# A change to a kernel

A Trainium2 kernel in raw Bass. Each change is traced through the code before it is run; then its result is given, and at the end why.

## The inputs

From the reference program:

~~~python
D_MODEL = 1024
BATCH = 1
SEQ = 256
DEPTH = 2
N_MIXERS = 2
N_MLA_LAYERS = (DEPTH + 1) // 2
N_SB_LAYERS = DEPTH // 2
BLOCK_Q = 128
EPS = 1e-6
MLA_HEADS = 8
MLA_Q_LORA = 384
MLA_KV_LORA = 256
MLA_NOPE = 128
MLA_ROPE = 64
MLA_V = 128
ROPE_THETA = 10000.0
POS_OFFSET_MAX = 4096
SB_HEADS = 8
SB_HEAD_DIM = D_MODEL // SB_HEADS
MEM_LEN = 256
MEM_HEADS = 4
MEM_HEAD_DIM = 128
D_FF = 4 * D_MODEL
NEG_BIG = -1e30
N_A_LAYERS = DEPTH // 2
N_B_LAYERS = DEPTH - N_A_LAYERS
ALPHA = (2.0 * DEPTH) ** 0.25
BETA = (8.0 * DEPTH) ** -0.25
LN_EPS = 1e-5
NEG_INF = -1e30
RET_HEADS = 4
RET_QK_DIM = D_MODEL // RET_HEADS
RET_V_DIM = 2 * D_MODEL // RET_HEADS
RET_CHUNK = 128
RET_IN = 2 * RET_HEADS * RET_QK_DIM + 2 * RET_HEADS * RET_V_DIM
NSA_HEADS = 16
NSA_GROUPS = 4
NSA_REP = NSA_HEADS // NSA_GROUPS
NSA_HEAD_DIM = D_MODEL // NSA_HEADS
N_BRANCH = 3
CMP_STRIDE = 16
CMP_LEN = 2 * CMP_STRIDE
CMP_HIDDEN = 256
SLC_BLOCK = 64
SLC_TOPK = 16
WINDOW = 512
Q_BLOCK = 128
def setup_inputs(seed=0):
    out = dict(first_inputs(seed))
    for name, value in second_inputs(seed + 1).items():
        if name != "x":
            out[name + "_2"] = value
    return out
def setup_inputs(seed=0):
    import zlib
    import numpy as np
    out = dict(_drawn_inputs(seed))
    spreads = {}
    factors = {'norm_mix': 3.725,
     'norm_cross': 8.0,
     'norm_mem': 7.554,
     'mla_g_q': 8.0,
     'mla_g_kv': 5.909,
     'ada_b_2': 3.32,
     'kv_ada_b_2': 29.213,
     'cmp_pe_2': 8.0,
     'cmp_b1_2': 62.566}
    for name, (base, spread) in spreads.items():
        noise = np.random.default_rng([zlib.crc32(name.encode()), seed]).standard_normal(out[name].shape)
        drawn = base * np.exp(spread * noise) if base else spread * noise
        out[name] = jnp.asarray(drawn.astype(out[name].dtype))
    for name, factor in factors.items():
        out[name] = (out[name] * factor).astype(out[name].dtype)
    return out
~~~

## The kernel

This version passes the check below. Parts that the changes do not touch are left out, as marked.

~~~python
import concourse.bass as bass
import numpy as np
from concourse import mybir
from contextlib import ExitStack
F32 = mybir.dt.float32
F32R = mybir.dt.float32r
I32 = mybir.dt.int32
U32 = mybir.dt.uint32
ALU = mybir.AluOpType
ACT = mybir.ActivationFunctionType
AX_X = mybir.AxisListType.X
P = 128
D = 1024
C = D // P
T = 256
TB = T // P
MEM = 256
D_FF = 4 * D
FF = D_FF // P
# ... lines 20 to 22 left out
SB_H, XA_H, HD = 8, 4, 128
# ... lines 24 to 40 left out
RING = 4
HOT = 4
# ... lines 43 to 50 left out
BANKS = 4
# ... lines 52 to 55 left out
    for name, count in (("setup", 0), ("mla", 24), ("cross0", 4), ("mlp0", 16), ("sb", 8),
                        ("cross1", 4), ("mlp1", 16), ("retention", 8), ("gates", 8), ("route0", 18),
                        ("weigh0", LOTS), ("nsa", 19), ("route1", 18), ("weigh1", LOTS)):
# ... lines 59 to 61 left out
UNITS = first_units()
# ... lines 63 to 65 left out
    for name, count in (("mla", C), ("cross_kv0", C), ("cross0", 4), ("mlp0", FF), ("sb_values", C), ("sb", C), ("cross_kv1", C), ("cross1", 4), ("mlp1", FF),
                        ("values", 2 * C), ("retention", 2 * C), ("experts0", P), ("compression", 4), ("nsa", C), ("experts1", P)):
# ... lines 68 to 72 left out
EVENT = {"cross0": 0, "mlp0": 1, "sb": 2, "cross1": 3, "mlp1": 4, "values": 5}
def shape_constants():
# ... lines 75 to 91 left out
    keep = np.concatenate([eye, iota, np.ones((P, P), f), np.zeros((P, P), f), causal,
# ... lines 93 to 122 left out
def build(nc, I, out):
    with ExitStack() as ctx:
# ... lines 125 to 133 left out
        tile_ring = sb("tile_ring", [P, RING, D])
        w_high = sb("w_high", [P, 2, D], F32R)
        w_low = sb("w_low", [P, 2, D], F32R)
        x_high = sb("x_high", [P, C, T], F32R)
        x_low = sb("x_low", [P, C, T], F32R)
        keep = sb("keep", [P, I["keep_const"].shape[1]])
# ... lines 140 to 173 left out
        ps = ctx.enter_context(nc.psum_tensor("ps", [P, 8, 512], F32))
        at = 0
# ... lines 176 to 179 left out
        ident, iota, ones, zeros = const(P), const(P), const(P), const(P)
# ... lines 181 to 298 left out
        unit_done = sem("unit_done")
        unit_taken = sem("unit_taken")
# ... lines 301 to 337 left out
        h_ready = sem("h_ready")
        x_rounded = sem("x_rounded")
        x_split = sem("x_split")
# ... lines 341 to 370 left out
        tile_loaded = [sem(f"tile_loaded{s}") for s in range(RING)]
        tile_used = sem("tile_used")
# ... lines 373 to 375 left out
        sums_turned = sem("sums_turned")
        high_ready = sem("high_ready")
        low_ready = sem("low_ready")
# ... lines 379 to 409 left out
        def _(sp):
# ... lines 411 to 414 left out
            def panels(count, issue, free):
                n0 = issued.n
# ... lines 417 to 431 left out
            def by_unit(per_panel=1):
                u0 = units.n
# ... lines 434 to 451 left out
            def stream_tiles(count, issue, free=None):
                n0 = split.n
# ... lines 454 to 466 left out
            def row_tiles(w, count, free=None):
                v = w.rearrange("(i p) d -> i p d", p=P)
                stream_tiles(count, lambda i, s: sp.dma_start(tile_ring[:, s, :], v[i]).then_inc(tile_loaded[s], 16), free)
            def weighed_rows(l):
                n0, w0 = split.n, l * P
                split.up(P)
                v = I["peer_v_2"][l].rearrange("(i p) d -> i p d", p=P)
                def tile(j, k, begun=True):
                    if begun or k >= RING:
                        sp.wait_ge(low_ready, j * (2 * RING) + (n0 + k - RING + 1))
                    else:
                        sp.wait_ge(*tile_freed[k])
                    sp.dma_start(tile_ring[:, k % RING, :], v[j * (2 * RING) + k]).then_inc(tile_loaded[k % RING], 16)
# ... lines 480 to 508 left out
            def column_tiles(w, n_units, col=0):
                v = w.rearrange("(c p) n -> p c n", p=P)
                def issue(i, s):
                    sp.dma_start(tile_ring[:, s, :].rearrange("p (c n) -> p c n", n=P),
                                 v[:, :, bass.ds(i * P + col, P)]).then_inc(tile_loaded[s], 16)
# ... lines 514 to 524 left out
            sp.dma_start(keep[:, :], I["keep_const"]).then_inc(const_loaded, 16)
# ... lines 526 to 675 left out
        def _(pe):
# ... lines 677 to 679 left out
            split, lifts, earlies, cuts = Count(), Count(), Count(), Count()
# ... lines 681 to 686 left out
            def open_unit():
                u = units.n
                units.up()
                if u >= BANKS:
                    pe.wait_ge(unit_taken, u - BANKS + 1)
                return u
            def all_taken():
                pe.wait_ge(unit_taken, units.n)
            def wait_operand():
                pe.wait_ge(operand_ready, operands.up())
            def stream(count, body):
                if count >= 2 * RING and count % RING == 0:
                    s0, u0 = panels.n, units.n
                    with pe.Fori(0, count // RING) as j:
                        for k in range(RING):
                            s = (s0 + k) % RING
                            pe.wait_ge(loaded[s], j * 16 + 16 * (loads[s] + 1))
                            pe.wait_ge(unit_taken, j * RING + (u0 + k - BANKS + 1))
                            body(s, u0 + k).then_inc(unit_done, 1)
# ... lines 706 to 736 left out
                    for c in chunks:
                        if len(parts) == 1 and (c - chunks[0]) % 2 == 0:
                            wait_operand()
                        mm = nc.tensor.matmul(ps[:, 7, a * T:(a + 1) * T], ones, sq[:, c, :],
                                              start=c == chunks[0], stop=c == chunks[-1])
                mm.then_inc(stats_done, 1)
            def sum_over(src, chunks):
# ... lines 744 to 754 stand in the diff
                pe.wait_ge(*low)
# ... lines 756 to 774 stand in the diff
                with pe.Fori(1 if early else 0, count // BANKS) as j:
                    four_units(j)
                split.up(2 * count)
                units.up(count)
            def late_squares(to=7):
                for b in range(C // 2):
                    pe.wait_ge(h_squared, earlies.n * (C // 2) + b + 1)
                    for c in (2 * b, 2 * b + 1):
                        mm = nc.tensor.matmul(ps[:, to, 0:T], ones, sq[:, c, :], start=c == 0, stop=c == C - 1)
                mm.then_inc(stats_done, 1)
            def value_rows(first_bank, chunk_ready=None, beside=None, x_parts=(x_high, x_low)):
                xh, xl = x_parts
                for k in range(C):
                    pe.wait_ge(high_ready, split.n + k + 1)
                    if chunk_ready:
                        pe.wait_ge(*chunk_ready(k))
                    for i, (x, w) in enumerate(((xh, w_high), (xl, w_high), (xh, w_low))):
                        if i == 2:
                            pe.wait_ge(low_ready, split.n + k + 1)
                        for b in range(TB):
                            for half in range(2):
                                mm = nc.tensor.matmul(ps[:, first_bank + 2 * b + half, :], x[:, k, b * P:(b + 1) * P],
                                                      w[:, k % 2, half * 512:(half + 1) * 512], start=k == 0 and i == 0,
                                                      stop=True, skip_group_check=True)
# ... lines 799 to 802 left out
            def split_token_rows(count, begun=False, freed=False):
                n0, r0 = split.n, cuts.n
                def tiles(j, opening=False):
                    for k in range(RING):
                        at = j * RING + (n0 + k + 1)
                        pe.wait_ge(high_ready, at)
                        pe.wait_ge(x_cut, j * RING + (r0 + k + 1))
                        xh, xl = x_high[:, k, :], x_low[:, k, :]
                        if begun and opening and k == 0:
                            xh, xl = first_chunk[:, 0, :], first_chunk[:, 1, :]
                        for i, (x, w) in enumerate(((xh, w_high), (xl, w_high), (xh, w_low))):
                            if i == 2:
                                pe.wait_ge(low_ready, at)
                            for b in range(TB):
                                for half in range(2):
# ... lines 818 to 821 left out
                                    mm = nc.tensor.matmul(ps[:, 4 + 2 * b + half, :], x[:, b * P:(b + 1) * P],
                                                          w[:, k % 2, half * 512:(half + 1) * 512],
                                                          start=opening and k == 0 and i == 0, stop=True, skip_group_check=True)
# ... lines 825 to 840 left out
            def masked(dst):
                return nc.tensor.matmul(dst, ident_r[:, :], causal_r, start=False, stop=True, skip_group_check=True)
# ... lines 843 to 904 left out
            def weigh_causal(v):
                def body(k, pT, dst):
                    nc.tensor.matmul(dst[:, 0:T], v(k, 0), pT[:, 0:T], start=True, stop=True)
                    return nc.tensor.matmul(dst[:, P:T], v(k, 1), pT[:, T:T + P], start=False, stop=True,
                                            skip_group_check=True)
# ... lines 910 to 978 left out
            def mla_scores(p, *dst):
                for b, (lo, hi) in enumerate(CAUSAL_SPANS):
                    blk_q = slice(b * P, (b + 1) * P)
                    for e in range(2):
                        nc.tensor.matmul(dst[e][:, lo:hi], QT[:, 2 * p + e, blk_q], KT[:, 2 * p + e, 0:hi - lo],
                                         start=True, stop=False, skip_group_check=True)
                    for e in range(2):
                        half = slice(ROPE * e, ROPE * e + ROPE)
                        nc.tensor.matmul(dst[e][:, lo:hi], qpe[half, p, blk_q], kpe[half, 0:hi - lo],
                                         start=False, stop=True, skip_group_check=True)
# ... lines 989 to 991 left out
            def mla_weigh(p, *pT):
                for e in range(2):
                    cols = slice((2 * p + e) * HD, (2 * p + e + 1) * HD)
                    nc.tensor.matmul(ps[:, 7, e * T:(e + 1) * T], VT[:, 0, cols], pT[e][:, 0:T], start=True, stop=True)
                    mm = nc.tensor.matmul(ps[:, 7, e * T + P:(e + 1) * T], VT[:, 1, cols], pT[e][:, T:T + P],
                                          start=False, stop=True, skip_group_check=True)
# ... lines 998 to 1001 left out
            def cross_and_mlp(l):
                def beside(k):
                    if k == 3:
                        late_squares(2)
# ... lines 1006 to 1012 left out
                pe.wait_ge(x_split, (EVENT[f"cross{l}"] + 1) * C)
                assert units.n == UNITS[f"cross{l}"] and units.n % BANKS == 0
                for q in range(2):
                    u = open_unit()
                    for a in range(2):
                        at = split.up()
                        column_products(ps[:, u % BANKS, a * T:(a + 1) * T], a, (high_ready, at),
                                        (low_ready, at)).then_inc((tile_used, unit_done)[a], 1)
                earlies.up()
# ... lines 1022 to 1033 left out
                        mm = nc.tensor.matmul(dst[:, b * T:(b + 1) * T], QT[:, h, b * P:(b + 1) * P], KT[:, h, :],
                                              start=True, stop=True)
                    return mm
                def weigh(h, pT, dst):
                    for kb in range(2):
                        mm = nc.tensor.matmul(dst[:, 0:T], VT[:, kb, h * HD:(h + 1) * HD], pT[:, kb * T:(kb + 1) * T],
                                              start=kb == 0, stop=kb == 1)
# ... lines 1041 to 1047 stand in the diff
            def factor(k):
                if k == 3:
                    late_squares(0)
                if k == 6:
                    wait_operand()
                    for b in range(TB):
                        mm = nc.tensor.transpose(ps[:, 1, b * P:(b + 1) * P], rstd[:, b * P:(b + 1) * P], ident)
                    mm.then_inc(factor_turned, 1)
            value_rows(4, lambda c: (x_split, earlies.n * C + c + 1), factor)
            earlies.up()
            wait_operand()
            split_columns(8)
# ... lines 1060 to 1062 left out
            for g in range(2):
                far, near = ps[:, 4 + g, :], [ps[:, 2 * g + p, :] for p in range(2)]
                nc.tensor.matmul(far, ident_r[:, :], strict_r[:, 0:P].unsqueeze(1).broadcast_to([P, 4, P]),
                                 start=True, stop=True, skip_group_check=True)
                for k in range(4):
                    mm = nc.tensor.matmul(far[:, k * P:(k + 1) * P], KT[:, 4 * g + k, P:T], QT[:, 4 * g + k, P:T],
                                          start=False, stop=True, skip_group_check=True)
                mm.then_inc(sb_scored, 1)
                for p in range(2):
                    nc.tensor.matmul(near[p], ident_r[:, :], strict_r.unsqueeze(1).broadcast_to([P, 2, T]),
                                     start=True, stop=True, skip_group_check=True)
                    for e in range(2):
                        h = 4 * g + 2 * p + e
                        mm = nc.tensor.matmul(near[p][:, e * T:(e + 1) * T], KT[:, h, 0:P], QT[:, h, :],
                                              start=False, stop=True, skip_group_check=True)
                    mm.then_inc(sb_scored, 1)
            for g in range(2):
                pe.wait_ge(sb_failed, 3 * g + 1)
                nc.tensor.matmul(ps[:, 4 + g, :], tail_sum, sb_fail[:, 4 + g, :], start=False, stop=True,
                                 skip_group_check=True).then_inc(sb_summed, 1)
                for p in range(2):
                    near = ps[:, 2 * g + p, :]
                    pe.wait_ge(sb_failed, 3 * g + p + 2)
                    nc.tensor.matmul(near, tail_sum, sb_fail[:, 2 * g + p, :], start=False, stop=True, skip_group_check=True)
                    nc.tensor.matmul(near.rearrange("p (e t) -> p e t", t=T)[:, :, P:T], all_sum,
                                     sb_fail[:, 4 + g, 2 * p * P:2 * (p + 1) * P].rearrange("p (e t) -> p e t", t=P),
                                     start=False, stop=True, skip_group_check=True).then_inc(sb_summed, 1)
            for g in range(2):
                for p in range(2):
# ... lines 1092 to 1094 left out
                    for e in range(2):
                        k = 2 * p + e
                        cols = slice((4 * g + k) * HD, (4 * g + k + 1) * HD)
                        nc.tensor.matmul(ps[:, 6 + p, e * T:(e + 1) * T], VT[:, 0, cols],
                                         sb_keep[:, 2 * g + p, e * T:(e + 1) * T], start=True, stop=True, skip_group_check=True)
                        mm = nc.tensor.matmul(ps[:, 6 + p, e * T + P:(e + 1) * T], VT[:, 1, cols],
                                              sb_keep[:, 4 + g, k * P:(k + 1) * P], start=False, stop=True, skip_group_check=True)
# ... lines 1102 to 1104 left out
            late_squares()
# ... lines 1106 to 1119 left out
            def peer(l):
                split_columns(8, early=True, split_chunk=lambda c: (ln_cut, l * C + c + 1))
# ... lines 1122 to 1132 left out
                t0, n0 = l * P, split.n
                u0 = UNITS[f"weigh{l}"]
                def tile(j, k, begun=True):
                    if begun:
                        pe.wait_ge(gate_stored, j * RING + (t0 + k - RING + 1))
                    at = j * RING + (n0 + k + 1)
                    column_products(ps[:, 4 + k % RING, 0:T], k % 2, (high_ready, at), (low_ready, at)).then_inc(act_sums, 1)
                def four_tokens(j, g):
                    u = u0 + g
                    pe.wait_ge(row_hot, j * RING + (l * LOTS + g + 1))
                    pe.wait_ge(act_row_hot, j * RING + (l * LOTS + g + 1))
                    pe.wait_ge(unit_taken, j * RING + (u - BANKS + 1))
# ... lines 1145 to 1183 left out
            def head_values(h):
                p = probT[:, h % 2, :]
                for e in range(4):
# ... lines 1187 to 1189 left out
                    mm = nc.tensor.matmul(dst[:, P:T], VR[:, 1, col:col + P], p[:, T:T + P], start=False, stop=True,
                                          skip_group_check=True)
# ... lines 1192 to 1197 left out
            def between_gates(s):
                if s == 1:
                    pe.wait_ge(unit_taken, UNITS["gates"])
# ... lines 1201 to 1218 left out
            def gate_unit(q):
                u = open_unit()
                for a in range(2):
                    at = split.up()
                    column_products(ps[:, u % BANKS, a * T:(a + 1) * T], a, (high_ready, at),
                                    (low_ready, at)).then_inc((tile_used, unit_done)[a], 1)
# ... lines 1225 to 1254 left out
            for c in range(2):
                pe.wait_ge(unit_taken, UNITS["nsa"] + c + 1)
# ... lines 1257 to 1301 left out
            pe.wait_ge(unit_taken, units.n - 1)
# ... lines 1303 to 1332 left out
            def nsa_weigh(k, *pT):
# ... lines 1334 to 1340 left out
                for e, half, g in halves:
                    mm = nc.tensor.matmul(dst[half, P:T], v[:, 1, g * NSA_D:(g + 1) * NSA_D], pT[e][:, T:T + P], start=False,
                                          stop=True, skip_group_check=True)
                if k % 2 == 1:
                    for e, half, g in halves:
                        mm = nc.tensor.matmul(dst[half, :], v_cmp[r0:r0 + N_CMP, g, :], pickT[r0:r0 + N_CMP, 2 * e + gh, :],
                                              start=False, stop=True, skip_group_check=True)
# ... lines 1348 to 1355 left out
        def _(act):
# ... lines 1357 to 1364 left out
            def exponentials(n, spans, before_last):
                a0, width = items.n, spans[-1][1]
                for i in range(n + 2):
                    if i == n + 1:
                        before_last()
                    if i >= 2:
                        a = a0 + i - 2
                        act.wait_ge(probs_turned, a + 1)
                        A(probT[:, a % 2, 0:width], turned(a)[:, 0:width], ACT.Copy).then_inc(turned_taken, 1)
# ... lines 1374 to 1382 left out
            def pair_exponentials(n):
                a0 = items.n
                for i in range(n + 3):
                    if i >= 3:
                        k = i - 3
                        act.wait_ge(probs_turned, a0 + k + 1)
                        A(probT_all[:, k % 4, :], pair_turned(k), ACT.Copy).then_inc(turned_taken, 1)
# ... lines 1390 to 1397 left out
            def value_high(k, panel):
                n = split.n + k
                act.wait_ge(tile_loaded[n % RING], 16 * (n // RING + 1))
                if k >= 2:
                    act.wait_ge(panel_used, panel + k - 1)
                A(w_high[:, k % 2, :], tile_ring[:, n % RING, :], ACT.Copy).then_inc(high_ready, 1)
            def square_pairs(event):
                for b in range(C // 2):
                    act.wait_ge(h_ready, event * (C // 2) + b + 1)
                    pair = slice(2 * b, 2 * b + 2)
                    A(sq[:, pair, :], hT[:, pair, :], ACT.Square).then_inc(h_squared, 1)
            def cross_and_mlp(l, u0, rows0):
                event, panel, q0 = EVENT[f"cross{l}"], ROWS[f"cross_kv{l}"], UNITS[f"cross{l}"]
                def rounded(chunks):
                    for c in chunks:
                        act.wait_ge(h_ready, event * (C // 2) + c // 2 + 1)
                        A(x_high[:, c, :], hT[:, c, :], ACT.Copy,
                          scale=vecs[:, V_CROSS + 8 * l + c:V_CROSS + 8 * l + c + 1]).then_inc(x_rounded, 1)
                def query_high(k):
                    n = split.n + C + k
                    act.wait_ge(tile_loaded[n % RING], 16 * (n // RING + 1))
                    if k < 2:
                        act.wait_ge(panel_used, panel + C - 1 + k)
                    elif k == 2:
                        act.wait_ge(tile_used, pairs.n + 1)
                    else:
                        act.wait_ge(unit_done, q0 + 1)
                    A(w_high[:, k % 2, :], tile_ring[:, n % RING, :], ACT.Copy).then_inc(high_ready, 1)
# ... lines 1426 to 1442 left out
                for b in range(TB):
                    A(tok[:, b, :], ps[:, 4 + 2 * b, :], ACT.Copy, scale=by_mem[:, b:b + 1]).then_inc(cross_keys, 1)
                query_high(2)
                query_high(3)
                split.up(C + 4)
                pairs.up(2)
                def chunk_made(i):
                    return out_taken, 4 + XA_H * l + i + 1
                exponentials(XA_H, FULL_SPANS, lambda: enter_rows(oT, chunk_made))
                token_rows(oT, 4, ROWS[f"cross{l}"], chunk_made=chunk_made)
                r0 = relus.n
# ... lines 1454 to 1464 stand in the diff
                def hidden_of(q, j, begun):
                    act.wait_ge(unit_taken, j * BANKS + (u0 + q + 1))
                    A(h1[:, bass.ds(j * (2 * BANKS) + 2 * q, 2), :],
                      relu[:, q % 2, :].rearrange("p (a t) -> p a t", t=T), ACT.Square).then_inc(hidden_ready, 1)
                r0, n0 = relus.n, split.n + FF
                def closing():
                    act.wait_ge(tile_loaded[0], 16 * (n0 // RING + 1))
                    A(w_high[:, 0, :], tile_ring[:, 0, :], ACT.Copy).then_inc(high_ready, 1)
                    act.wait_ge(hidden_ready, r0 + 1)
                    A(first_chunk[:, 0, :], h1[:, 0, :], ACT.Copy).then_inc(row_high, 1)
                high_columns(FF // 2, u0, hidden_of, opened, lambda: deviation([D], eps_rms), closing)
                relus.up(FF // 2)
                token_rows(h1, FF, rows0, (hidden_ready, relus.n), entered=True)
            def high_columns(count, u0, tail=None, opened=None, first=None, closing=None):
                n0, p0 = split.n, pairs.n
                def high(k, j, begun=True):
                    act.wait_ge(tile_loaded[k % RING], j * 32 + 16 * (n0 // RING + k // RING + 1))
                    if begun or k >= 2:
                        if k % 2 == 0:
                            act.wait_ge(tile_used, j * BANKS + (p0 + k // 2))
                        else:
                            act.wait_ge(unit_done, j * BANKS + (u0 + k // 2))
                    A(w_high[:, k % 2, :], tile_ring[:, k % RING, :], ACT.Copy).then_inc(high_ready, 1)
                def body(j, begun=True, ahead=True):
                    for q in range(BANKS):
                        for k in (2 * q + 2, 2 * q + 3):
                            if k < 2 * BANKS or ahead:
                                high(k, j, begun)
                        if first and not begun and q == 0:
                            first()
                        if closing and not ahead and q == BANKS - 1:
                            act.wait_ge(tile_used, p0 + count)
# ... lines 1497 to 1499 left out
                if opened:
                    opened(high)
                else:
                    high(0, 0, False)
                    high(1, 0, False)
# ... lines 1505 to 1512 left out
            def enter_rows(src, chunk_made):
                act.wait_ge(*chunk_made(0))
                A(x_high[:, 0, :], src[:, 0, :], ACT.Copy).then_inc(row_high, 1)
            def token_rows(src, count, rows0, cleared=None, each=None, between=None, entered=False, chunk_made=None):
                n0, r0 = split.n, row_highs.n
                def chunk(k, j):
# ... lines 1519 to 1522 left out
                    A(x_high[:, k % RING, :], src[:, j * RING + k, :], ACT.Copy).then_inc(row_high, 1)
                def body(j, begun=True, ahead=True):
                    for k in range(RING):
                        if begun or k >= 1 or chunk_made or not entered:
                            act.wait_ge(tile_loaded[k], j * 16 + 16 * (n0 // RING + 1))
                            if begun or k >= 2:
                                act.wait_ge(panel_used, j * RING + (rows0 + k - 1))
                            A(w_high[:, k % 2, :], tile_ring[:, k, :], ACT.Copy).then_inc(high_ready, 1)
# ... lines 1531 to 1548 left out
                for b in (0, 2):
                    A(tok[:, b, :], ps[:, 4 + b, :], ACT.Copy).then_inc(act_lifted, 1)
            def weighed_rows(l, rows0):
                n0, w0 = split.n, l * P
                def chunk(k, j):
                    act.wait_ge(gate_weighed, j * (2 * RING) + (w0 + k + 1))
                    A(x_high[:, k % RING, :], gates[:, j * (2 * RING) + k, :], ACT.Copy).then_inc(row_high, 1)
                def body(j, begun=True, ahead=True):
                    for k in range(2 * RING):
                        if begun or k >= 1:
                            act.wait_ge(tile_loaded[k % RING], j * 32 + 16 * (n0 // RING + k // RING + 1))
                            if begun or k >= 2:
                                act.wait_ge(panel_used, j * (2 * RING) + (rows0 + k - 1))
                            A(w_high[:, k % 2, :], tile_ring[:, k % RING, :], ACT.Copy).then_inc(high_ready, 1)
# ... lines 1563 to 1572 left out
                for b in (0, 2):
                    A(tok[:, b, :], ps[:, 4 + b, :], ACT.Copy).then_inc(act_lifted, 1)
            def mem_high(l, chunks):
                for c in chunks:
                    A(m_high[:, c, :], memT[:, c, :], ACT.Copy,
# ... lines 1578 to 1587 left out
            act.wait_ge(unit_taken, 3)
# ... lines 1589 to 1598 left out
            A(ident_r[:, :], ident, ACT.Copy).then_inc(mask_ready, 1)
            A(causal_r, causal, ACT.Copy).then_inc(mask_ready, 1)
# ... lines 1601 to 1607 left out
            def behind_values(count, panel):
                def opened(high):
                    for k in range(2):
                        act.wait_ge(panel_used, panel + count - 1 + k)
                        high(k, 0, False)
# ... lines 1613 to 1617 left out
            for c in range(C):
                act.wait_ge(h_ready, EVENT["sb"] * (C // 2) + c // 2 + 1)
                A(x_high[:, c, :], hT[:, c, :], ACT.Copy,
                  scale=vecs[:, V_MIX + 8 + c:V_MIX + 9 + c]).then_inc(x_rounded, 1)
            value_high(2, panel)
            square_pairs(EVENT["sb"])
# ... lines 1624 to 1629 left out
            A(strict_r, strict, ACT.Copy).then_inc(mask_ready, 1)
# ... lines 1631 to 1658 left out
            A(causal_r, causal, ACT.Copy).then_inc(mask_ready, 1)
# ... lines 1660 to 1664 left out
            square_pairs(EVENT["values"])
# ... lines 1666 to 1669 left out
            for c in range(C):
                act.wait_ge(final_normed, c + 1)
                for dst in (whole_x, x_high):
# ... lines 1673 to 1675 left out
                    value_high(c - 1, panel)
            for k in range(C - 1, 2 * C):
                value_high(k, panel)
            norms = Count()
            def layer_norm(m=None):
                n = norms.up() - 1
                for b in range(C // 2):
# ... lines 1683 to 1688 stand in the diff
                for c in range(C):
                    act.wait_ge(normed, n * C + c + 1)
                    A(xn[:, c, :], hT[:, c, :], ACT.Identity, bias=shifts[:, n * C + c:n * C + c + 1],
# ... lines 1692 to 1698 stand in the diff
                        A(x_high[:, c, :], whole_x[:, c, :], ACT.Identity,
                          bias=shifts[:, n * C + c:n * C + c + 1]).then_inc(modulated, 1)
                return opened
            def peer(l):
                high_columns(8, UNITS[f"route{l}"], opened=rounded_norm(2 * l))
                t0, n0, u0 = l * P, split.n, UNITS[f"weigh{l}"]
                m0 = l * (2 + P - WEIGH_FROM) + 2
                def high(k, j, begun=True):
                    act.wait_ge(tile_loaded[k % RING], j * 16 + 16 * (n0 // RING + k // RING + 1))
                    if begun or k >= 2:
                        act.wait_ge(act_sums, j * RING + (t0 + k - 1))
                    A(w_high[:, k % 2, :], tile_ring[:, k % RING, :], ACT.Copy).then_inc(high_ready, 1)
# ... lines 1711 to 1717 left out
                def tiles(j, raise_block=None):
                    for k in range(RING):
                        high(k + 2, j)
# ... lines 1721 to 1735 left out
                def weigh_tiles(j, ahead=True):
                    for k in range(RING):
                        high(WEIGH_FROM + k + 2, j)
                        gelu_apart(WEIGH_FROM + k, j)
                        if k + 2 < RING or ahead:
                            act.wait_ge(unit_done, j * RING + (u0 + k + 1))
                            rows_of(j, k + 2)
                act.wait_ge(unit_done, UNITS[f"route{l}"] + 8)
                for k in range(2):
                    high(k, 0, begun=False)
                for i in range(2 * BANKS):
                    u = UNITS[f"route{l}"] + 8 + i
                    act.wait_ge(unit_done, u + 1)
                    A(score[i // 4][:, 4 * (i % 4):4 * (i % 4) + 4, :], bank(u).rearrange("p (k n) -> p k n", n=P),
                      ACT.Copy).then_inc(unit_taken, 1)
# ... lines 1751 to 1762 left out
                act.wait_ge(unit_taken, u0)
# ... lines 1764 to 1769 left out
                for k in range(RING - 1):
                    if k + 2 < RING:
                        high(P - RING + k + 2, 0)
                    gelu_apart(P - RING + k, 0)
                split.up(P)
                act.wait_ge(tile_loaded[0], 16 * (split.n // RING + 1))
                A(w_high[:, 0, :], tile_ring[:, 0, :], ACT.Copy).then_inc(high_ready, 1)
                act.wait_ge(gate_weighed, l * P + 1)
                A(first_chunk[:, 0, :], gates[:, 0, :], ACT.Copy).then_inc(row_high, 1)
# ... lines 1779 to 1781 left out
            n0, p0, u0 = split.n, pairs.n, UNITS["gates"]
            def gate_high(k):
                act.wait_ge(tile_loaded[k % RING], 16 * (n0 // RING + k // RING + 1))
                if k % 2 == 0:
                    act.wait_ge(tile_used, p0 + k // 2)
                else:
                    act.wait_ge(unit_done, u0 + k // 2)
                A(w_high[:, k % 2, :], tile_ring[:, k % RING, :], ACT.Copy).then_inc(high_ready, 1)
            def gate_silu(h):
                act.wait_ge(unit_taken, u0 + 2 * (h + 1))
                own = gT[:, 4 * h:4 * h + 4, :]
                A(own, own, ACT.Silu).then_inc(ret_gated, 1)
            def beside_gates(s):
                if 2 <= s <= 5:
                    h = s - 2
                    for e2 in range(2):
                        act.wait_ge(ret_out, 2 * h + e2 + 1)
                        A(oT[:, 4 * h + 2 * e2:4 * h + 2 * e2 + 2, :], ps[:, 5 + e2, :].rearrange("p (a t) -> p a t", t=T),
                          ACT.Copy).then_inc(ret_lifted, 1)
# ... lines 1801 to 1821 left out
            act.wait_ge(tile_used, pairs.n)
# ... lines 1823 to 1827 left out
            act.wait_ge(unit_taken, UNITS["nsa"] + 9)
# ... lines 1829 to 1848 left out
        def _(v):
# ... lines 1850 to 1856 left out
            def take(count, op, n=1):
                if count >= 2 * BANKS and count % BANKS == 0:
                    u0 = units.n
                    with v.Fori(0, count // BANKS) as j:
                        for k in range(BANKS):
                            v.wait_ge(unit_done, j * BANKS + (u0 + k + 1))
                            op(j * BANKS + k, u0 + k).then_inc(unit_taken, 1)
                    units.up(count)
                else:
                    for i in range(count):
                        v.wait_ge(unit_done, units.up())
                        op(i, units.n - 1).then_inc(unit_taken, 1)
# ... lines 1869 to 1872 left out
            def low_columns(count, op, done=unit_done, taken=unit_taken, looped=True, beside=None, opened=None, first=None, closing=None):
                n0, u0 = split.n, units.n
                def low(k, j):
                    v.wait_ge(high_ready, j * (2 * BANKS) + (n0 + k + 1))
                    V.tensor_tensor(w_low[:, k % 2, :], tile_ring[:, k % RING, :], w_high[:, k % 2, :].bitcast(F32),
                                    ALU.subtract).then_inc(low_ready, 1)
                def body(j, ahead=True, first=None):
                    for q in range(BANKS):
# ... lines 1881 to 1887 left out
                        v.wait_ge(done, j * BANKS + (u0 + q + 1))
                        op(j * BANKS + q, u0 + q if looped else u0 + j * BANKS + q).then_inc(taken, 1)
# ... lines 1890 to 1908 left out
            def enter_rows(src, at):
                v.wait_ge(high_ready, at + 1)
                V.tensor_tensor(w_low[:, 0, :], tile_ring[:, 0, :], w_high[:, 0, :].bitcast(F32), ALU.subtract).then_inc(low_ready, 1)
# ... lines 1912 to 1914 left out
            def cut_first(src):
                v.wait_ge(row_high, row_highs.n + 1)
                V.tensor_tensor(x_low[:, 0, :], src[:, 0, :], x_high[:, 0, :].bitcast(F32), ALU.subtract).then_inc(x_cut, 1)
            def low_first():
                v.wait_ge(high_ready, split.n + 1)
                V.tensor_tensor(w_low[:, 0, :], tile_ring[:, 0, :], w_high[:, 0, :].bitcast(F32),
                                ALU.subtract).then_inc(low_ready, 1)
            def token_rows(src, count, beside=None, behind_row=None, entered=False):
                n0, r0 = split.n, row_highs.n
# ... lines 1924 to 1927 left out
                def body(j, ahead=True, entered=False):
                    for k in range(RING):
                        if k >= 1 or not entered:
                            v.wait_ge(high_ready, j * RING + (n0 + k + 1))
                            V.tensor_tensor(w_low[:, k % 2, :], tile_ring[:, k, :], w_high[:, k % 2, :].bitcast(F32),
                                            ALU.subtract).then_inc(low_ready, 1)
# ... lines 1934 to 1957 left out
            def weighed_rows(l, merge):
                n0, r0 = split.n, row_highs.n
# ... lines 1960 to 1969 left out
                def body(j, ahead=True, entered=False):
                    for k in range(2 * RING):
                        if k >= 1 or not entered:
                            v.wait_ge(high_ready, j * (2 * RING) + (n0 + k + 1))
                            V.tensor_tensor(w_low[:, k % 2, :], tile_ring[:, k % RING, :], w_high[:, k % 2, :].bitcast(F32),
                                            ALU.subtract).then_inc(low_ready, 1)
# ... lines 1976 to 1997 left out
            def turned_residual(panels, behind=None):
                lift_sums(panels)
                for b in range(4):
# ... lines 2001 to 2004 left out
                    if behind:
                        ins.then_inc(h_ready, 1)
# ... lines 2007 to 2010 left out
            def value_low(k):
                n = split.n + k
                v.wait_ge(high_ready, n + 1)
                V.tensor_tensor(w_low[:, k % 2, :], tile_ring[:, n % RING, :], w_high[:, k % 2, :].bitcast(F32),
                                ALU.subtract).then_inc(low_ready, 1)
# ... lines 2016 to 2144 left out
            V.tensor_tensor(lat[:, 4, :], z[:, 0:T], rstd[:, 0:T], ALU.mult).then_inc(unit_taken, 1)
            v.wait_ge(unit_taken, units.n)
# ... lines 2147 to 2166 left out
            for i in range(5):
                v.wait_ge(unit_done, units.up())
                z = bank(units.n - 1)
                if i == 0:
                    V.tensor_tensor(kpe, z[:, 0:T], cosT, ALU.mult).then_inc(dve_step, 1)
                    V.tensor_tensor(pe_tmp[:, 0:T], z[:, T:2 * T], sinT, ALU.mult).then_inc(unit_taken, 1)
                    dst = kpe
                else:
                    dst = qpe[:, i - 1, :]
                    V.tensor_tensor(dst, dst, cosT, ALU.mult).then_inc(dve_step, 1)
                    V.tensor_tensor(pe_tmp[:, 0:T], z[:, 0:T], sinT, ALU.mult).then_inc(unit_taken, 1)
                settle()
                v.wait_ge(unit_taken, units.n)
# ... lines 2180 to 2233 left out
            def cross_and_mlp(l):
                event = EVENT[f"cross{l}"]
                def x_low_of_cross(chunks):
                    for c in chunks:
                        v.wait_ge(x_rounded, event * C + c + 1)
                        V.scalar_tensor_tensor(x_low[:, c, :], hT[:, c, :], vecs[:, V_CROSS + 8 * l + c:V_CROSS + 8 * l + c + 1],
                                               x_high[:, c, :].bitcast(F32), ALU.mult, ALU.subtract).then_inc(x_split, 1)
# ... lines 2241 to 2273 left out
                u0 = units.n
                def opened(low):
                    lift_sums(4)
                    def pair_of(b):
# ... lines 2278 to 2280 left out
                        V.tensor_tensor(pair, ps[:, b, :].rearrange("p (a t) -> p a t", t=T), pair,
                                        ALU.add).then_inc(h_ready, 1)
                    def x_low_of(c):
                        v.wait_ge(x_rounded, EVENT[f"mlp{l}"] * C + c + 1)
                        V.scalar_tensor_tensor(x_low[:, c, :], hT[:, c, :], vecs[:, V_MLP + 8 * l + c:V_MLP + 8 * l + c + 1],
                                               x_high[:, c, :].bitcast(F32), ALU.mult, ALU.subtract).then_inc(x_split, 1)
# ... lines 2287 to 2318 left out
            def sb_x_low(c):
                v.wait_ge(x_rounded, EVENT["sb"] * C + c + 1)
                V.scalar_tensor_tensor(x_low[:, c, :], hT[:, c, :], vecs[:, V_MIX + 8 + c:V_MIX + 9 + c],
                                       x_high[:, c, :].bitcast(F32), ALU.mult, ALU.subtract).then_inc(x_split, 1)
# ... lines 2323 to 2328 left out
            turned_residual(FF, sb_chunks)
# ... lines 2330 to 2346 left out
            def lift_values_behind(low):
                low(0, 0)
# ... lines 2349 to 2353 left out
                low(1, 0)
# ... lines 2355 to 2387 left out
            low_first()
# ... lines 2389 to 2398 left out
            def final_low(c):
                v.wait_ge(final_shaped, c + 1)
                V.tensor_tensor(x_low[:, c, :], whole_x[:, c, :], x_high[:, c, :].bitcast(F32), ALU.subtract).then_inc(x_split, 1)
# ... lines 2402 to 2421 left out
            def split_norm(n, m):
                def shaped(c):
                    V.scalar_tensor_tensor(whole_x[:, c, :], hT[:, c, :], mods[:, m + 8 + c:m + 9 + c], rstd[:, 0:T],
                                           ALU.mult, ALU.mult).then_inc(normed, 1)
                def opened(low):
                    shaped(0)
                    shaped(1)
                    for c in range(C):
                        if c + 2 < C:
                            shaped(c + 2)
# ... lines 2432 to 2439 stand in the diff
                    normed_chunk(n, c).then_inc(dve_step, 1)
                    settle()
                    shifted_chunk(n, c)
                return opened, whole_chunk
            def layer_norm(g, n, panels, split=False, turned=False):
                V.tensor_scalar(hT[:, :, :], hT[:, :, :], ALPHA, None, ALU.mult).then_inc(dve_step, 1)
                settle()
# ... lines 2447 to 2455 left out
                                                     mods[:, g + c:g + c + 1], hT[:, c, :], ALU.mult, ALU.add)
                    operand(ins)
                v.wait_ge(operand_ready, operands.n)
                v.wait_ge(mean_done, means.up())
                V.tensor_scalar(rstd[:, T:2 * T], ps[:, 7, 0:T], 1.0 / D, None, ALU.mult).then_inc(dve_step, 1)
                settle()
                mean = rstd[:, T:2 * T].unsqueeze(1).broadcast_to([P, 2, T])
# ... lines 2463 to 2468 stand in the diff
                if split:
                    return
                for c in range(C):
                    normed_chunk(n, c).then_inc(normed, 1)
                for c in range(C if n < 3 else 0):
                    v.wait_ge(modulated, n * C + c + 1)
                if n == 3:
# ... lines 2476 to 2480 left out
            def peer(l, norm):
                opened, whole_chunk = norm
                low_columns(8, copy_pair(pqT), looped=False, opened=opened, beside=whole_chunk)
                n0, tiles = split.n, Count()
                def low(k, j=0):
                    v.wait_ge(high_ready, j * RING + (n0 + k + 1))
                    V.tensor_tensor(w_low[:, k % 2, :], tile_ring[:, k % RING, :], w_high[:, k % 2, :].bitcast(F32),
                                    ALU.subtract).then_inc(low_ready, 1)
# ... lines 2489 to 2503 left out
                def tile():
                    k = tiles.up() - 1
                    low(k)
# ... lines 2507 to 2514 left out
                v.wait_ge(unit_taken, units.up(2 * BANKS))
# ... lines 2516 to 2617 left out
                v.wait_ge(unit_taken, units.n)
                u0 = units.n
                wide = iota.unsqueeze(1).broadcast_to([P, HOT, P])
                def rows_of(j, g):
                    t = j * (HOT * RING) + HOT * g
                    cols = slots[:, 1, bass.ds(t, HOT)].unsqueeze(2).broadcast_to([P, HOT, P])
# ... lines 2624 to 2632 left out
                def weigh_tiles(j, ahead=True):
                    for k in range(RING):
# ... lines 2635 to 2638 left out
                        V.tensor_tensor(own, ps[:, u % BANKS, :].rearrange("p (t i) -> p i t", i=P), own,
                                        ALU.mult).then_inc(unit_taken, 1)
                        if k + 2 < RING or ahead:
                            rows_of(j, k + 2)
                        v.wait_ge(unit_taken, j * RING + (u + 1))
# ... lines 2644 to 2677 left out
            def rotated(i, u):
# ... lines 2679 to 2681 left out
                v.wait_ge(unit_taken, u)
# ... lines 2683 to 2693 left out
            def gate_low(k):
                v.wait_ge(high_ready, g0 + k + 1)
                V.tensor_tensor(w_low[:, k % 2, :], tile_ring[:, k % RING, :], w_high[:, k % 2, :].bitcast(F32),
                                ALU.subtract).then_inc(low_ready, 1)
# ... lines 2698 to 2752 left out
            v.wait_ge(unit_taken, units.n)
# ... lines 2754 to 2801 left out
            v.wait_ge(unit_taken, units.n)
# ... lines 2803 to 2871 left out
~~~

## The check

Each version is built for the chip and then run in the instruction-level simulator with its race detector on. The run must end, and the outputs must be finite and agree with the reference within bounds. A version can fail by a data race, a semaphore race, a deadlock, NaN or inf, wrong values, a read of memory that it has not written, or a refusal by the build. The simulator fills memory that was never written with NaN and refuses most reads of bytes that still belong to an earlier tile. The race detector takes semaphore waits and drains, with what follows from them, as order. Queue order serves between TensorE's matmuls and transposes, except in the row-tile case below; on another engine it does not order a compute instruction's write after an earlier compute instruction's read, whatever the distance. It also counts as data races, when nothing orders them, two engines on one PSUM bank and 32-partition quadrant, reads included; two matmuls from different row tiles of one tiling mode into one bank and quadrant; and two Pool instructions in which different Q7 cores both read or both write the same 16 partitions, the cores being counted from each operand's start partition. A wait on an engine's compute instruction covers its earlier compute instructions. Most reads of SBUF or PSUM bytes last written under another tensor's name are refused, padding included.

## Change 1, to the kernel above

~~~diff
--- before.py
+++ after.py
@@ -744,11 +744,9 @@
                 for c in chunks:
                     mm = nc.tensor.matmul(ps[:, 7, 0:T], ones, src[:, c, :], start=c == chunks[0], stop=c == chunks[-1])
                 mm.then_inc(mean_done, 1)
-            def column_products(dst, a, high, low, chunk_ready=None):
+            def column_products(dst, a, high, low):
                 pe.wait_ge(*high)
                 for c in range(C):
-                    if chunk_ready:
-                        pe.wait_ge(*chunk_ready(c))
                     cols = w_high[:, a, c * P:(c + 1) * P]
                     nc.tensor.matmul(dst, cols, x_high[:, c, :], start=c == 0, stop=False)
                     nc.tensor.matmul(dst, cols, x_low[:, c, :], start=False, stop=False)
@@ -756,19 +754,40 @@
                 for c in range(C):
                     mm = nc.tensor.matmul(dst, w_low[:, a, c * P:(c + 1) * P], x_high[:, c, :], start=False, stop=c == C - 1)
                 return mm
-            def split_columns(count, early=None, split_chunk=None):
+            def split_columns(count, early=None, split_chunk=None, bank_free=None):
                 n0, u0 = split.n, units.n
+                def opening_unit(chunk_ready):
+                    dst = ps[:, u0 % BANKS, :]
+                    pe.wait_ge(unit_taken, u0 - BANKS + 1)
+                    if bank_free:
+                        pe.wait_ge(*bank_free)
+                    nc.tensor.matmul(dst, zeros, keep[:, 0:2 * T], start=True, stop=True, skip_group_check=True)
+                    pe.wait_ge(high_ready, n0 + 2)
+                    for c in range(C):
+                        pe.wait_ge(*chunk_ready(c))
+                        for a in range(2):
+                            cols = w_high[:, a, c * P:(c + 1) * P]
+                            for x in (x_high, x_low):
+                                nc.tensor.matmul(dst[:, a * T:(a + 1) * T], cols, x[:, c, :], start=False, stop=True,
+                                                 skip_group_check=True)
+                    for a in range(2):
+                        pe.wait_ge(low_ready, n0 + a + 1)
+                        for c in range(C):
+                            mm = nc.tensor.matmul(dst[:, a * T:(a + 1) * T], w_low[:, a, c * P:(c + 1) * P], x_high[:, c, :],
+                                                  start=False, stop=True, skip_group_check=True)
+                        mm.then_inc((tile_used, unit_done)[a], 1)
                 def four_units(j, early=None):
-                    for k in range(2 * BANKS):
+                    if early:
+                        opening_unit(split_chunk or (lambda c: (x_split, earlies.n * C + c + 1)))
+                        if not split_chunk:
+                            early()
+                    for k in range(2 if early else 0, 2 * BANKS):
                         q, a = k // 2, k % 2
                         if a == 0:
                             pe.wait_ge(unit_taken, j * BANKS + (u0 + q - BANKS + 1))
                         at = j * (2 * BANKS) + (n0 + k + 1)
-                        chunk_ready = early and k == 0 and (split_chunk or (lambda c: (x_split, earlies.n * C + c + 1)))
-                        column_products(ps[:, (u0 + q) % BANKS, a * T:(a + 1) * T], a, (high_ready, at), (low_ready, at),
-                                        chunk_ready).then_inc((tile_used, unit_done)[a], 1)
-                        if early and k == 1 and not split_chunk:
-                            early()
+                        column_products(ps[:, (u0 + q) % BANKS, a * T:(a + 1) * T], a, (high_ready, at),
+                                        (low_ready, at)).then_inc((tile_used, unit_done)[a], 1)
                 if early:
                     four_units(0, early)
                     earlies.up(0 if split_chunk else 1)
@@ -1041,7 +1060,7 @@
                     return mm
                 attend(XA_H, 1, scores, turn_full, weigh)
                 split_token_rows(4, freed={7: (out_taken, outs.n)})
-                split_columns(FF // 2, late_squares)
+                split_columns(FF // 2, late_squares, bank_free=(h_ready, EVENT[f"mlp{l}"] * (C // 2) + 1))
                 hidden.up(FF // 2)
                 split_token_rows(FF, lambda bank: (hidden_ready, hidden.n - FF // 2 + 1))
             cross_and_mlp(0)
@@ -1454,11 +1473,11 @@
                 opens.up()
                 def opened(high):
                     high(0, 0, False)
+                    high(1, 0, False)
                     for c in range(C):
                         act.wait_ge(h_ready, EVENT[f"mlp{l}"] * (C // 2) + c // 2 + 1)
                         A(x_high[:, c, :], hT[:, c, :], ACT.Copy,
                           scale=vecs[:, V_MLP + 8 * l + c:V_MLP + 8 * l + c + 1]).then_inc(x_rounded, 1)
-                    high(1, 0, False)
                     for b in range(C // 2):
                         pair = slice(2 * b, 2 * b + 2)
                         A(sq[:, pair, :], hT[:, pair, :], ACT.Square).then_inc(h_squared, 1)
@@ -1683,6 +1702,9 @@
                     act.wait_ge(centered, n * C // 2 + b + 1)
                     pair = slice(2 * b, 2 * b + 2)
                     A(sq[:, pair, :], hT[:, pair, :], ACT.Square).then_inc(squared, 1)
+                if n in (0, 2):
+                    act.wait_ge(tile_loaded[0], 16 * (split.n // RING + 1))
+                    A(w_high[:, 0, :], tile_ring[:, 0, :], ACT.Copy).then_inc(high_ready, 1)
                 deviation([D], eps_ln)
                 if m is None:
                     return
@@ -1692,7 +1714,6 @@
                       scale=mods[:, m + 8 + c:m + 9 + c]).then_inc(modulated, 1)
             def rounded_norm(n):
                 def opened(high):
-                    high(0, 0, False)
                     high(1, 0, False)
                     for c in range(C):
                         act.wait_ge(normed, n * C + c + 1)
@@ -2432,8 +2453,6 @@
                         v.wait_ge(modulated, n * C + c + 1)
                         V.scalar_tensor_tensor(x_low[:, c, :], whole_x[:, c, :], shifts[:, n * C + c:n * C + c + 1],
                                                x_high[:, c, :].bitcast(F32), ALU.add, ALU.subtract).then_inc(ln_cut, 1)
-                        if c == 4:
-                            low(0, 0)
                     low(1, 0)
                 def whole_chunk(q, j):
                     c = j * BANKS + q
@@ -2463,6 +2482,8 @@
                 for b in range(C // 2):
                     pair = hT[:, 2 * b:2 * b + 2, :]
                     V.tensor_tensor(pair, pair, mean, ALU.subtract).then_inc(centered, 1)
+                if split:
+                    low_first()
                 v.wait_ge(std_ready, stds.up())
                 V.reciprocal(rstd[:, 0:T], std[:, 0:T]).then_inc(dve_step, 1)
                 settle()
~~~

### Trace

1. Hunks in order.
   - `column_products` loses `chunk_ready`.
   - `split_columns` gains `bank_free` and `opening_unit`. That unit writes a whole bank `ps[:, u0 % BANKS, :]` with a zeros matmul, then interleaves both panels' products; `four_units` starts at k=2 when `early`.
   - The MLP call passes `bank_free=(h_ready, EVENT*4+1)`.
   - ACT, MLP opening: `high(1, 0, False)` moves before the eight `x_high` roundings.
   - ACT `layer_norm`: for n in (0, 2), tile 0 is copied to `w_high[:, 0]` after the squares, and `rounded_norm` drops `high(0)`.
   - V: `low(0, 0)` leaves the c==4 spot of `split_norm`, and `low_first()` appears in `layer_norm` after the centering when `split`.

2. Arithmetic of the opening unit. Does the zero matmul seed the bank correctly? `nc.tensor.matmul(dst, zeros, keep[:, 0:2 * T], start=True...)`: stationary [128,128], moving [128,512], output 512 fp32, exactly one 2 KiB bank. The first 512 columns of `keep` are `eye, iota, ones, zeros`, all finite and 128 wide, so each product is 0. Per the Trainium skill's PSUM page, a starting matmul clears the bits of the whole bank and sets them on the columns it writes, while a later non-starting one adds where the bit is set. All 512 columns are written, so the products with `start=False` add onto 0 in both halves, and no second start clears the first half's sums. For each a the terms are w_high·x_high, w_high·x_low and w_low·x_high over eight chunks, the same set as before. Values hold.

3. Legality and order on the array. All operands cover 128 partitions, so there is one row tile and queue order suffices between the matmuls. `zeros` and `keep` are F32 like the `ones`/`sq` pair; the rest are F32R as before. `const_loaded` brings `keep`, and PE has used `ones` and `ident` from the same tensor before any MLP. Nothing here is unwritten.

4. Counters. The opening unit increments `tile_used` once after panel 0's low products and `unit_done` once after panel 1's, the same two increments that k=0 and k=1 made. Then k=2 waits `high_ready` n0+3 and `unit_taken` u0-2; k=7 is the last, n0+8. The loop from j=1 calls `four_units(j)` with the inner `early=None`, so it starts at k=0: at = 8+n0+1. Counts match. ACT `high(2)` waits `tile_used` p0+1 and `high(3)` waits `unit_done` u0+1. By the first, every `w_high` product of the opening has already preceded the low products on PE, so neither overwrite is early.

5. Bank reuse in the MLP. Could the zero matmul collide with V still reading residual sums? `first_units` starts mlp0 at 0+24+4=28, bank 0, if the unprinted lines add no padding; the printed assertion makes cross start at a multiple of 4, and four units follow, so it is bank 0 either way. `pair_of(b)` reads `ps[:, b, :]` and increments `h_ready`. mlp0 waits 1*4+1=5; event 0 gave 4, so 5 is the pair from bank 0. mlp1 waits 17, after events 0 to 3 gave 16. V may still read banks 1 to 3, which are different banks; k=2 writes bank 1 only after all eight `x_split` waits, hence after `h_ready` for all pairs. That wait closes the question.

6. Bank reuse in the peers, where `bank_free` is None. route0 starts at 88 (bank 0), route1 at 157 (bank 1) by the printed counts. V reads the turned sums into `hT`, then emits `centered`; ACT waits `centered` before each `sq` and emits `squared`; the statistics matmuls on PE read `sq`. Those must precede `split_columns` in PE's queue, since `ln_cut` depends on the deviation, so PE reaches the zero matmul only after V's reads. `unit_taken` u0-3 handles the bank's former unit. The PE lines themselves (1106–1119) are left out, but the printed chain forces that order.

7. ACT `high(1)` moved up in the MLP. It writes `w_high[:, 1]`; the last reader is panel k=3 of the four output-projection panels. Formerly `h_ready` stood in front. Is anything left? `token_rows` ends with `A(tok[:, b, :], ps[:, 4 + b, :], ACT.Copy)` for banks 4 and 6. Those banks' last writes are the i==2 matmuls of k=3, issued after both w_high passes (i=0, 1), and matmuls complete in program order, as the Trainium skill's TensorE page has it. V's read of `w_high[:, 1]` for `w_low` precedes `low_ready`, which PE waited for before i==2. The wait for the lift is in left-out lines, yet any wait that orders the PSUM read also covers these reads.

8. Progress in the MLP. `high(1)` needs `tile_loaded[1]`; SP's ring reuse rests on `low_ready` of the preceding projection tiles, finished by then. PE's `high_ready` n0+2 comes from ACT before any rounding, then `x_split` c from V after `x_rounded`, then `low_ready`. `late_squares` keeps its place after panel 1, and `deviation` still follows `high(2)`, `high(3)`. No edge points back.

9. ACT early tile in the norm. `tile_loaded[0]` is awaited at 16*(split.n//RING+1), identical to what `high(0, 0, False)` used with n0=`split.n`, provided nothing raises `split` between `layer_norm` and `peer`; the callers are not shown. `rounded_norm(2*l)` takes n=0 and 2, matching `n in (0, 2)`, and only that path drops its `high(0)`. `high_ready` rises once for tile 0, then `high(1)`. The old content of `w_high[:, 0]` was read by panels whose sums V used before `centered`, which ACT has awaited.

10. V `low_first`. It waits `high_ready` split.n+1, writes `w_low[:, 0]` from `tile_ring[:, 0]` and raises `low_ready` once, replacing the removed `low(0, 0)`. Former PE reads of `w_low[:, 0]` precede `mean_done`, awaited earlier. Cycle check: V issues all `centered` first; ACT squares, copies the tile, then runs `deviation`; V then passes `std_ready`. The tile load waits only on ring release as far as the printed SP lines show; the `free` argument for this call is left out. The inputs `tile_ring` and `w_high` start at partition 0, so the two-input rule is met.

11. Peer order after that: ACT `high(1)`, then chunks; V shapes, cuts, then `low(1, 0)`; PE takes high n0+2, `ln_cut` 1 to 8, low n0+1, low n0+2. V's cutting does not wait for PE, so low(1) arrives.

12. Weighing. No fault was found. The riskiest new access is the zero matmul into a bank V reads shortly before; `bank_free=(h_ready, EVENT[f"mlp{l}"] * (C // 2) + 1)` closes it for the MLPs and `act.wait_ge(centered, ...)` with the statistics for the peers. The residual doubt is an unseen SP gate on the route tiles. The forecast is a pass.

Verdict before the run: it passes the check (chance of passing: 84 in 100).

### Result

The version passed the check.

## Why change 1 passed

A near version failed with a data race:

~~~text
PsumBankConflict: PSUM bank conflict (core 0): DVE READ(ps) and the earlier PE WRITE(ps) both use PSUM bank 0, partitions 0-31, and nothing orders them: the earlier instruction is PE instruction #642 and engine DVE is only synchronized with PE instructions through #637.
Prior Instruction I-3102 :  PE Matmult wait:S[unit_taken]>=25 out=[dt.float32@ps_set:[[4096, 128], [1, 512]]] in=[dt.float32@keep_set:[[704, 128], [1, 512]], dt.float32@keep_set+384:[[704, 128], [1, 128]]] start_tensor_calc=True stop_tensor_calc=True tile_size=(128, 128) tile_position=(0, 0) 
[cut]
~~~

From that version to this one:

~~~diff
--- before.py
+++ after.py
@@ -755,9 +755,11 @@
                     mm = nc.tensor.matmul(dst, w_low[:, a, c * P:(c + 1) * P], x_high[:, c, :], start=False, stop=c == C - 1)
                 return mm
-            def split_columns(count, early=None, split_chunk=None):
+            def split_columns(count, early=None, split_chunk=None, bank_free=None):
                 n0, u0 = split.n, units.n
                 def opening_unit(chunk_ready):
                     dst = ps[:, u0 % BANKS, :]
                     pe.wait_ge(unit_taken, u0 - BANKS + 1)
+                    if bank_free:
+                        pe.wait_ge(*bank_free)
                     nc.tensor.matmul(dst, zeros, keep[:, 0:2 * T], start=True, stop=True, skip_group_check=True)
                     pe.wait_ge(high_ready, n0 + 2)
@@ -1059,5 +1061,5 @@
                 attend(XA_H, 1, scores, turn_full, weigh)
                 split_token_rows(4, freed={7: (out_taken, outs.n)})
-                split_columns(FF // 2, late_squares)
+                split_columns(FF // 2, late_squares, bank_free=(h_ready, EVENT[f"mlp{l}"] * (C // 2) + 1))
                 hidden.up(FF // 2)
                 split_token_rows(FF, lambda bank: (hidden_ready, hidden.n - FF // 2 + 1))
~~~

The most breakable place is the zero matmul that opens an MLP's bank. Before the change, `column_products` ran `pe.wait_ge(*chunk_ready(c))` before its first write. For the MLP that was `x_split`, raised after `x_rounded`, which ACT raises after `h_ready`, so V had already read the bank. `opening_unit` now writes `ps[:, u0 % BANKS, :]` ahead of any chunk wait, while `unit_taken` covers only the bank's former unit, not the residual sums placed there since.

The near version lacked the `bank_free` wait. Its message shows the zero matmul: `wait:S[unit_taken]>=25`, inputs `keep_set` and `keep_set+384`. With u0 = 28, u0 - 4 + 1 = 25 and the bank is 28 % 4 = 0, so this is mlp0. DVE's read of bank 0, partitions 0-31, was synchronized with PE only through #637, not #642. The message does not name the DVE instruction; likely it is `pair_of`, which adds `ps[:, b, :]` and raises `h_ready`.

`bank_free=(h_ready, EVENT[f"mlp{l}"] * (C // 2) + 1)` waits for 5 in mlp0 and 17 in mlp1: the first pair, from bank 0. Banks 1 to 3 are written only after all eight chunk waits.

The deciding rule comes from the check and the message: two engines on one bank and quadrant need an order. The Trainium skill's PSUM page calls the same overlap a hardware error.

The trace in hindsight. The forecast was right. Step 5 decided it: bank 0, the waits for 5 and 17, and the later banks behind the chunk waits all recount correctly, and the message's 25 confirms its start of 28.

Step 6 is unsupported in "route1 at 157 (bank 1) by the printed counts": the count for `weigh0` is `LOTS`, whose value is not printed, and 157 needs it to be 32. Its start of 88 for route0 recounts, if the left-out lines of `first_units` add nothing. Step 11's "`ln_cut` 1 to 8" holds only for the first peer: `l * C + c + 1` gives 9 to 16 for the second.

Steps 6, 7, 9 and 10 rested partly on left-out lines: PE's statistics, the wait for the lift, the callers of the norm and the SP gate. The pass settles, in the simulator, the doubt about the SP gate on the route tiles.

To carry over. When a zeroing or opening matmul is moved ahead of the operand waits of a PSUM unit, check whether those waits also ordered another engine's earlier read of that bank, and find the wait that now does so.
